# A change to a kernel

A Trainium2 kernel in Tile for eight cores. Each change is traced through the code before it is run; then its result is given, and at the end why.

## The inputs

From the reference program:

~~~python
D_MODEL = 1024
BATCH = 1
SEQ = 2048
DEPTH = 1
MEM_LEN = 256
N_MIXERS = 2
CHUNK = 64
NORM_EPS = 1e-6
GLA_HEADS = 4
GLA_DK = (D_MODEL // 2) // GLA_HEADS
GLA_DV = D_MODEL // GLA_HEADS
GLA_GATE_RANK = 16
GLA_TAU = 16.0
HGRN_EXPAND = 128
HGRN_HEADS = D_MODEL // HGRN_EXPAND
HGRN_DF = HGRN_EXPAND
HGRN_FDIM = HGRN_HEADS * HGRN_DF
HGRN_DI = D_MODEL // HGRN_HEADS
XA_HEADS = 4
XA_DH = 128
XA_DIM = XA_HEADS * XA_DH
MLP_HIDDEN = 4 * D_MODEL
MIX_OUT_DIM = D_MODEL + XA_DIM
GLA_SPLITS = (GLA_HEADS * GLA_DK, GLA_HEADS * GLA_DK, GLA_HEADS * GLA_DV, GLA_GATE_RANK, D_MODEL, XA_DIM)
HGRN_SPLITS = (HGRN_FDIM, HGRN_FDIM, D_MODEL, D_MODEL, XA_DIM)
GLA_IN_DIM = sum(GLA_SPLITS)
HGRN_IN_DIM = sum(HGRN_SPLITS)
kernel_name = "hybrid_gla_hgrn2_memxattn_sqrelu"
_drawn_inputs = setup_float32
def setup_float32(seed: int = 0) -> dict:
    key = jax.random.key(0)
    ks = jax.random.split(key, 20)
    n_gla = len(range(0, DEPTH, N_MIXERS))
    n_hgrn = len(range(1, DEPTH, N_MIXERS))
    f32 = jnp.float32
    def w(k, shape, fan_in):
        return jax.random.normal(k, shape, f32) * (fan_in ** -0.5)
    def gain(k, shape):
        return 1.0 + 0.02 * jax.random.normal(k, shape, f32)
    return {
        "x": jax.random.normal(ks[0], (BATCH, SEQ, D_MODEL), f32),
        "mem": jax.random.normal(ks[1], (BATCH, MEM_LEN, D_MODEL), f32),
        "norm_mix": gain(ks[2], (DEPTH, D_MODEL)),
        "norm_mem": gain(ks[3], (DEPTH, D_MODEL)),
        "w_kv": w(ks[4], (DEPTH, D_MODEL, 2 * XA_DIM), D_MODEL),
        "w_out": w(ks[5], (DEPTH, MIX_OUT_DIM, D_MODEL), MIX_OUT_DIM),
        "norm_mlp": gain(ks[6], (DEPTH, D_MODEL)),
        "w_up": w(ks[7], (DEPTH, D_MODEL, MLP_HIDDEN), D_MODEL),
        "w_down": w(ks[8], (DEPTH, MLP_HIDDEN, D_MODEL), MLP_HIDDEN),
        "gla_w_in": w(ks[9], (n_gla, D_MODEL, GLA_IN_DIM), D_MODEL),
        "gla_w_gate2": w(ks[10], (n_gla, GLA_GATE_RANK, GLA_HEADS * GLA_DK), GLA_GATE_RANK),
        "gla_b_gate": 0.1 * jax.random.normal(ks[11], (n_gla, GLA_HEADS * GLA_DK), f32),
        "gla_out_gain": gain(ks[12], (n_gla, GLA_DV)),
        "hgrn_w_in": w(ks[13], (n_hgrn, D_MODEL, HGRN_IN_DIM), D_MODEL),
        "hgrn_lower_bounds": 0.1 * jax.random.normal(ks[14], (DEPTH, HGRN_FDIM), f32),
        "hgrn_out_gain": gain(ks[15], (n_hgrn, HGRN_DI)),
        "final_norm": gain(ks[16], (D_MODEL,)),
    }
def setup_float32(seed=0):
    import zlib
    import numpy as np
    out = dict(_drawn_inputs(seed))
    spreads = {}
    factors = {'norm_mix': 2.81,
     'norm_mem': 8.0,
     'norm_mlp': 9.997,
     'gla_out_gain': 18.874,
     'final_norm': 8.103}
    for name, (base, spread) in spreads.items():
        noise = np.random.default_rng([zlib.crc32(name.encode()), seed]).standard_normal(out[name].shape)
        drawn = base * np.exp(spread * noise) if base else spread * noise
        out[name] = __import__('jax').numpy.asarray(drawn.astype(out[name].dtype))
    for name, factor in factors.items():
        out[name] = (out[name] * factor).astype(out[name].dtype)
    return out
def setup_inputs():
    return {k: jnp.asarray(v).astype(jnp.bfloat16) for k, v in setup_float32(0).items()}
~~~

## The kernel

This version passes the check below. Parts that the changes do not touch are left out, as marked.

~~~python
from contextlib import ExitStack
import numpy as np
import concourse.bass as bass
import concourse.tile as tile
from concourse import mybir
from concourse.libnrt import PhysicalAddress
from concourse.replica_groups import get_dma_mask_from_physical, logical_to_physical_core_id
BF = mybir.dt.bfloat16
F32 = mybir.dt.float32
ALU = mybir.AluOpType
ACTF = mybir.ActivationFunctionType
AX = mybir.AxisListType
ENG = mybir.EngineType
P = 128
D = 1024
KT = D // P
TOK = 256
NT = TOK // P
H = 4
DV = 256
EPS = 1e-6
ITAU = 1.0 / 16.0
QS = float(P) ** -0.5
LIM = 1100.0
GROUPS = [list(range(8))]
EIGHT = ("core_a", "core_b", "hbm")
def input_shard_spec():
    return {
        "x": (None, EIGHT, None),
        "mem": (None, EIGHT, None),
        "w_kv": (None, None, EIGHT),
    }
def kernel(tc: tile.TileContext, ins: dict, outs: list) -> None:
    nc = tc.nc
    V, S, G, T = nc.vector, nc.scalar, nc.gpsimd, nc.tensor
# ... lines 36 to 44 left out
    with ExitStack() as es:
        cst = es.enter_context(tc.sbuf_pool(name="cst", bufs=1))
        wp = es.enter_context(tc.sbuf_pool(name="wp", bufs=10))
        ps = es.enter_context(tc.psum_pool(name="ps", bufs=8))
        sm = es.enter_context(tc.sbuf_pool(name="sm", bufs=4))
        tr = es.enter_context(tc.sbuf_pool(name="tr", bufs=9))
        gla_es = ExitStack()
        gl = gla_es.enter_context(tc.sbuf_pool(name="gl", bufs=1))
        es.enter_context(tc.manual_schedule(
            engines={ENG.PE, ENG.Activation, ENG.DVE, ENG.Pool, ENG.SP}))
        def b2(shape, dt=BF):
            return tr.tile(shape, dt, name="b2")
        def f4(shape, dt):
            return gl.tile(shape, dt, name="f4", bufs=4)
        def bank(dt=F32):
            return ps.tile([P, 512 if dt == F32 else 1024], dt, name="bank")
        loads = []
        gates = []
        flag = cst.tile([1, 2], F32, name="flag")
        def load(dst, src, ahead=2):
            i = nc.sync.dma_start(out=dst, in_=src)
            while gates:
                tc.add_manual_dep(
# ... lines 68 to 71 left out
            if len(loads) >= ahead:
                tc.add_manual_dep(
# ... lines 74 to 76 left out
                )
            loads.append(i)
            return i
        xn = cst.tile([P, NT, D], BF, name="xn")
        xv = ins["x"][0].rearrange("(t p) d -> p t d", p=P)
        for c in range(2):
            nc.sync.dma_start(out=xn[:, :, c * 512 : c * 512 + 512], in_=xv[:, :, c * 512 : c * 512 + 512])
        rows = cst.tile([32, P], BF, name="rows")
        S.dma_start(out=rows[0:8, :], in_=ins["norm_mix"][0].rearrange("(k p) -> k p", p=P))
        S.preload_act_table_set("natural_log_exp_and_others")
        wg2 = cst.tile([P, 512], BF, name="wg2")
        w_g = cst.tile([P, KT, 32], BF, name="w_g")
        zero = cst.tile([P, P], BF, name="zero")
# ... lines 90 to 92 left out
        S.dma_start(out=wg2[16:17, :], in_=ins["gla_b_gate"][:])
        def win(c0):
            w = wp.tile([P, KT, 512], BF, name="w")
            load(w[:], w_in[:, :, c0 : c0 + 512])
            return w
        w_k = wp.tile([P, KT, 512], BF, name="w")
        for c in range(4):
            load(w_k[:, 2 * c : 2 * c + 2, :], w_in[:, 2 * c : 2 * c + 2, 512:1024], 4)
            if c == 1:
                memn = gl.tile([32, D], BF, name="memn")
# ... lines 103 to 106 left out
        w_v = [wp.tile([P, KT, 512], BF, name="w") for _ in range(2)]
# ... lines 108 to 111 left out
        wkv = gl.tile([P, KT, P], BF, name="wkv")
# ... lines 113 to 115 left out
        def wrow(src, c):
            w = wp.tile([P, 4, D], BF, name="w")
            load(w[:], src[:, 4 * c : 4 * c + 4, :])
            return w
        def gate_next(on):
            gates.append(on)
        ones = cst.tile([P, TOK], F32, name="ones")
        V.memset(ones[:], 1.0)
        epst = cst.tile([P, 1], F32, name="epst")
        V.memset(epst[:], EPS)
        onesb = cst.tile([P, P], BF, name="onesb")
        V.memset(onesb[:], 1.0)
        glr = cst.tile([P, TOK], BF, name="glr")
        onet = cst.tile([P, 1], F32, name="onet")
        V.memset(onet[:], 1.0)
        mhalf = cst.tile([P, H], F32, name="mhalf")
        V.memset(mhalf[:], -0.5)
        eyes = cst.tile([P, 2 * P], BF, name="eyes")
# ... lines 134 to 136 left out
        brow = cst.tile([P, 2], F32, name="brow")
        G.tensor_copy(brow[:, 0:1], ident[:, 16:17])
        G.tensor_scalar(brow[:, 1:2], brow[:, 0:1], -1.0, 1.0, ALU.mult, ALU.add)
        G.affine_select(mask, mask, [[1, P]], ALU.is_ge, 0.0, base=0, channel_multiplier=-1)
        for q in range(4):
            G.dma_start(out=wg2[q * 32 : q * 32 + 16, :], in_=ins["gla_w_gate2"][0])
        at = gl.tile([P, H * NT, P], BF, name="at")
        G.memset(at[64:128, :, 0:64], 0.0)
        sout = gl.tile([P, 8, P], BF, name="sout")
        G.memset(sout[:, 0, :], 0.0)
        sst = gl.tile([P, 8, 132], BF, name="sst")
        G.memset(sst[:, :, 128:132], 0.0)
        def warm(n):
            pw = bank()
            for _ in range(n):
                T.matmul(pw[:, 0:P], zero[:], zero[:], start=True, stop=True)
        warm(22)
        def rstd_act(ms, nm, bias=None):
            ln = sm.tile(list(ms.shape), F32, name="ln_" + nm)
            S.activation(ln[:], ms, ACTF.Ln, bias=(bias or epst)[:])
            r = sm.tile(list(ms.shape), F32, name="rs_" + nm)
            S.activation(r[:], ln[:], ACTF.Exp, scale=-0.5)
            return r
        def transpose8(dst, src):
            for k in range(KT):
                T.transpose(dst[:, k * P : (k + 1) * P], src[:, k * P : (k + 1) * P], ident)
        def gained(dst, pt, gain, k0):
            V.tensor_tensor(
                dst, pt[:, 0 : 4 * P].rearrange("p (k t) -> p k t", k=4),
                gain[:, k0 : k0 + 4].unsqueeze(2).to_broadcast([P, 4, P]), ALU.mult,
            )
        hT = gl.tile([P, KT, TOK], BF, name="hT")
        msx = cst.tile([P, NT], F32, name="msx")
        ptx = [bank(BF) for _ in range(4)]
        def x_transpose(i):
            for t in range(NT):
                for k in range(2):
                    T.transpose(
                        ptx[i][:, (t * 2 + k) * P : (t * 2 + k + 1) * P],
                        xn[:, t, (2 * i + k) * P : (2 * i + k + 1) * P], ident,
                    )
        def x_gained(i):
            V.tensor_tensor(
                hT[:, 2 * i : 2 * i + 2, :].rearrange("p k (t f) -> p t k f", t=NT),
                ptx[i][:, 0:512].rearrange("p (t k f) -> p t k f", t=NT, k=2),
                g_mix[:, 2 * i : 2 * i + 2].unsqueeze(1).unsqueeze(3).to_broadcast([P, NT, 2, P]), ALU.mult,
            )
        rows2 = cst.tile([32, P], BF, name="rows2")
# ... lines 185 to 189 left out
        grow = cst.tile([P, DV], BF, name="grow")
        isv = cst.tile([P, 2], F32, name="isv")
        pid = G.partition_id()
        G.dma_start(out=isv[:], in_=half_d[bass.ds(pid * P, P), :])
        msp = cst.tile([P, 2, NT], F32, name="msp")
        def x_square(c, t):
            junk = b2([P, D])
            S.activation(
                junk[:, 0:512], xn[:, t, c * 512 : c * 512 + 512], ACTF.Square, scale=1.0 / 32.0,
                accum_out=msp[:, c, t : t + 1],
            )
        ptr = bank(BF)
        T.transpose(ptr[:, 0:8], rows[0:8, :], ident[0:8, 0:8])
        g_mix = cst.tile([P, 8], F32, name="g_mix")
# ... lines 204 to 213 left out
        def k_quarter(kq):
            for c in range(H):
                for k in (2 * kq, 2 * kq + 1):
                    T.matmul(
                        pks[c][:, 0:TOK], w_k[:, k, c * P : (c + 1) * P], hT[:, k, :],
                        start=k == 0, stop=k == KT - 1,
                    )
        k_quarter(0)
        x_transpose(3)
        V.tensor_tensor(msx[:], msp[:, 0, :], msp[:, 1, :], ALU.add)
        x_gained(3)
        ln = sm.tile([P, NT], F32, name="ln_x")
        S.activation(ln[:], msx[:], ACTF.Ln, bias=epst[:])
        rsx = cst.tile([P, NT], F32, name="rsx")
        S.activation(rsx[:], ln[:], ACTF.Exp, scale=-0.5)
        msm = cst.tile([32, 1], F32, name="msm")
        junk = b2([P, D])
        S.activation(junk[0:32, :], memn[:], ACTF.Square, scale=1.0 / 32.0, accum_out=msm[:])
        lnm = sm.tile([32, 1], F32, name="ln_m")
        S.activation(lnm[:], msm[:], ACTF.Ln, bias=epst[0:32, :])
        rsm = sm.tile([32, 1], F32, name="rs_m")
        S.activation(rsm[:], lnm[:], ACTF.Exp, scale=-0.5)
        rhb = sm.tile([P, NT], BF, name="rhb")
        rlo = sm.tile([P, NT], F32, name="rlo")
        diag = b2([P, 2, NT, P])
        V.tensor_copy(rhb[:], rsx[:])
        for t in range(NT):
# ... lines 241 to 244 left out
        hrs = cst.tile([P, NT], F32, name="hrs")
        G.tensor_scalar(hrs[:], rsx[:], 0.5, None, ALU.mult)
        ihr2 = cst.tile([P, NT], F32, name="ihr2")
        G.tensor_scalar(ihr2[:], msx[:], EPS, 4.0, ALU.add, ALU.mult)
        fold = {}
        for w, dt in ((64, BF), (32, BF), (32, F32)):
            m = cst.tile([P, P], dt, name="fold%d%s" % (w, "f" if dt == F32 else "b"))
            for c in range(0, P, w):
                for b in range(0, P, w):
                    G.tensor_copy(m[b : b + w, c : c + w], ident[b : b + w, b : b + w])
            fold[w, dt] = m
        k_quarter(1)
        k_quarter(2)
# ... lines 258 to 269 left out
        rsG = cst.tile([P, TOK], F32, name="rsG")
        S.activation(rsG[:], pr[:, 0:TOK], ACTF.Identity, scale=brow[:, 1:2], bias=brow[:, 0:1])
        rsB = cst.tile([P, TOK], F32, name="rsB")
        S.copy(rsB[:], pr[:, 0:TOK])
        V.scalar_tensor_tensor(glr[:], pg[:, 0:TOK], brow[:, 0:1], rsG[:], ALU.add, ALU.mult)
        mn = b2([P, D])
        V.tensor_scalar(mn[0:32, :], memn[:], rsm[:], None, ALU.mult)
        def proj_T(w, dst, c2, scale, between=None, out=True):
            pb = bank()
            for c in range(2):
# ... lines 280 to 290 left out
            def put(c=None):
                sl = slice(0, 2) if c is None else slice(c, c + 1)
                V.scalar_tensor_tensor(o[:, sl], pv[:, sl], scale, rb[:, sl], ALU.mult, ALU.mult)
            if not out:
                return put
            put()
        kT = gl.tile([P, H, TOK], BF, name="kT")
        absz = f4([P, H, TOK], F32)
        bc = gl.tile([P, H, TOK], F32, name="bc")
        pzs = []
        def gate_z():
            for h2 in range(2):
                pz = bank()
                for hh in range(2):
                    h = h2 * 2 + hh
                    T.matmul(
                        pz[:, hh * TOK : (hh + 1) * TOK], wg2[:, h * P : (h + 1) * P], glr[:],
                        start=True, stop=True,
                    )
                pzs.append(pz)
                az = absz[:, h2 * 2 : h2 * 2 + 2, :]
                S.activation(az, pz[:].rearrange("p (h t) -> p h t", h=2), ACTF.Abs)
                S.activation(az, az, ACTF.Exp, scale=-1.0)
                S.activation(az, az, ACTF.Ln, bias=onet[:])
        k_quarter(3)
        gate_z()
# ... lines 317 to 320 left out
        gcol = cst.tile([P, 18], F32, name="gcol")
# ... lines 322 to 326 left out
        mTs = gl.tile([P, KT, 32], BF, name="mTs")
# ... lines 328 to 338 left out
        bes = cst.tile([P, H], F32, name="bes")
        kh = b2([P, H, TOK])
        def gate_half(h2):
            sl = slice(h2 * 2, h2 * 2 + 2)
# ... lines 343 to 346 left out
            for h in (h2 * 2, h2 * 2 + 1):
                V.tensor_tensor_scan(bc[:, h, :], ones[:], absz[:, h, :], 0.0, ALU.mult, ALU.add)
            V.tensor_scalar(bes[:, sl], bc[:, sl, TOK - 1], ITAU, None, ALU.mult)
            e = b2([P, 2, TOK])
            for hh in range(2):
                h = h2 * 2 + hh
                S.activation(e[:, hh, :], bc[:, h, :], ACTF.Exp, bias=bes[:, h : h + 1], scale=-ITAU)
            return e
        def kh_mult(h2, e):
            sl = slice(h2 * 2, h2 * 2 + 2)
            V.tensor_tensor(kh[:, sl, :], kT[:, sl, :], e[:], ALU.mult)
        vt = gl.tile([P, NT, D], BF, name="vt")
        def v_out(n, t, pb, eng):
            o = vt[:, t, n * 512 : (n + 1) * 512]
            if eng is S:
                S.activation(o, pb[:], ACTF.Identity, scale=rsx[:, t : t + 1])
            else:
                for c in range(2):
                    V.tensor_scalar(
                        o[:, c * DV : (c + 1) * DV], pb[:, c * DV : (c + 1) * DV],
                        rsx[:, t : t + 1], None, ALU.mult,
                    )
        def v_mm(n, t, pb, ks):
            for k in ks:
                T.matmul(
                    pb[:], hT[:, k, t * P : (t + 1) * P], w_v[n][:, k, :],
                    start=k == 0, stop=k == KT - 1,
                )
# ... lines 375 to 379 left out
        for t in range(NT):
            v_out(0, t, pvs[t], S)
        gate_e.append(gate_half(1))
        khn = gl.tile([P, H * NT, P], BF, name="khn")
        def kh_transpose(h2):
            pt = bank(BF)
            for i in range(4):
                h = h2 * 2 + i // NT
                T.transpose(pt[:, i * P : (i + 1) * P], kh[:, h, (i % NT) * P : (i % NT + 1) * P], ident)
            V.tensor_copy(khn[:, h2 * 4 : h2 * 4 + 4, :].rearrange("p i d -> p (i d)"), pt[:, 0:512])
        def state_local(h2, eng):
# ... lines 391 to 399 left out
            if eng is V:
                V.tensor_copy(o, i)
            else:
                S.copy(o, i)
        def decays(n, m, ref):
            w = f4([P, n, m], F32)
            b = bc[:].rearrange("p h t -> p (h t)").rearrange("p (n m) -> p n m", n=n)
            G.tensor_tensor(w[:], b, b[:, :, ref : ref + 1].to_broadcast([P, n, m]), ALU.subtract)
            return w
        def exp_to(dst, src, sign):
            S.activation(dst, src, ACTF.Exp, scale=sign * ITAU)
        qT = gl.tile([P, H, TOK], BF, name="qT")
        kh_mult(0, gate_e[0])
# ... lines 413 to 427 left out
        kvm = gl.tile([P, TOK], BF, name="kvm")
# ... lines 429 to 434 left out
        kvr = gl.tile([P, 2, TOK], BF, name="kvr")
        S.copy(kvr[:, 0, :], pk[:, 0:TOK])
        S.activation(kvr[:, 1, :], pk[:, 0:TOK], ACTF.Identity, scale=isv[:, 0:1])
        v_mm(1, 1, pvs[1], range(4, KT))
        v_out(1, 1, pvs[1], V)
        pt = bank(BF)
        for m in range(2):
            T.transpose(pt[:, m * P : (m + 1) * P], kvr[:, 0, m * P : (m + 1) * P], ident)
        V.scalar_tensor_tensor(kvm[:], pt[:, 0:TOK], isv[:, 1:2], kvr[:, 1, :], ALU.mult, ALU.add)
        state_local(0, V)
        state_local(1, S)
        w_r = [wp.tile([P, KT, 512], BF, name="w")]
        load(w_r[0][:, 0:4, :], w_in[:, 0:4, 2064:2576])
        rcv = gl.tile([P, 8, 132], BF, name="rcv")
        kva = gl.tile([P, 8, TOK], BF, name="kva")
# ... lines 450 to 460 left out
        load(w_r[0][:, 4:8, :], w_in[:, 4:8, 2064:2576])
        w_r.append(win(2576))
        nc.sync.dma_start(out=grow[:], in_=ins["gla_out_gain"][0].partition_broadcast(P))
        V.tensor_scalar(wd[:], wd[:], LIM, -LIM, ALU.min, ALU.max)
        e1, e2 = b2([P, 16, 64]), b2([P, 16, 64])
        exp_to(e1[:], wd[:], -1.0)
        eb = b2([P, 8, P])
        exp_to(eb[:, :, 0:64], wb[:, :, 0:64], -1.0)
        exp_to(eb[:, :, 64:128], wb[:, :, 64:128], 1.0)
        qd = gl.tile([P, 16, 64], BF, name="qd")
        kd = gl.tile([P, 16, 64], BF, name="kd")
        qb = gl.tile([P, 8, 64], BF, name="qb")
        kb = gl.tile([P, 8, 64], BF, name="kb")
# ... lines 474 to 480 left out
        aj = cst.tile([P, 8], F32, name="aj")
        V.tensor_tensor(aj[:], rcv[:, :, 128], rcv[:, :, 129], ALU.add)
        S.activation(aj[:], aj[:], ACTF.Exp, scale=ITAU)
        acc = gl.tile([P, 8, P], F32, name="acc")
        G.tensor_copy(sout[:, 1, :], rcv[:, 0, 0:P])
        for r in range(1, 7):
            V.scalar_tensor_tensor(
                acc[:, r + 1, :], rcv[:, 0, 0:P] if r == 1 else acc[:, r, :], aj[:, r : r + 1],
                rcv[:, r, 0:P], ALU.mult, ALU.add,
            )
            G.tensor_copy(sout[:, r + 1, :], acc[:, r + 1, :])
# ... lines 492 to 494 left out
        sin = gl.tile([P, 8, P], BF, name="sin")
# ... lines 496 to 506 left out
        exp_to(e2[:], wd[:], 1.0)
        ea = b2([P, H, TOK])
        exp_to(ea[:, :, 0:P], wa[:, :, 0:P], -1.0)
        exp_to(ea[:, :, P:TOK], wa[:, :, P:TOK], 1.0)
        qa = gl.tile([P, H, P], BF, name="qa")
        ka = gl.tile([P, H, P], BF, name="ka")
        qi = gl.tile([P, H, TOK], BF, name="qi")
        ei = b2([P, H, TOK])
        exp_to(ei[:], bc[:], 1.0)
        S.preload_act_table_set("exp_and_others")
        V.tensor_tensor(qd[:], e2[:], q16, ALU.mult)
        V.tensor_tensor(qb[:], q8[:, :, 64:128], eb[:, :, 64:128], ALU.mult)
        sg = gl.tile([P, NT, D], BF, name="sg")
        def proj_r(n, t, out=True):
            pb = bank()
            for k in range(KT):
# ... lines 523 to 525 left out
                )
            th = b2([P, 512])
            S.activation(th[:], pb[:], ACTF.Tanh, scale=hrs[:, t : t + 1])
            def put():
                o = sg[:, t, n * 512 : (n + 1) * 512]
                V.scalar_tensor_tensor(o, th[:], 1.0, pb[:], ALU.add, ALU.mult)
            if not out:
                return put
            put()
        def gate_gain(n, t, eng):
            o = sg[:, t, n * 512 : (n + 1) * 512].rearrange("p (h v) -> p h v", h=2)
            eng.tensor_tensor(o, o, grow[:].unsqueeze(1).to_broadcast([P, 2, DV]), ALU.mult)
        xqT = b2([P, H, TOK])
        proj_T(w_xq, xqT, 0, QS)
        proj_T(w_xq, xqT, 1, QS)
# ... lines 541 to 543 left out
        at01 = gl.tile([P, H, P], BF, name="at01")
        def intra():
            for g in range(2):
                pb = bank()
                eng = V
                for ii in range(4):
                    i = g * 4 + ii
                    o = ii * P
                    T.matmul(pb[0:64, o : o + 64], kd[:, 2 * i, :], qd[:, 2 * i, :], start=True, stop=True)
                    T.matmul(pb[0:64, o + 64 : o + 128], kb[:, i, :], qb[:, i, :], start=True, stop=True)
                    T.matmul(pb[64:128, o + 64 : o + 128], kd[:, 2 * i + 1, :], qd[:, 2 * i + 1, :], start=True, stop=True)
                pv = pb[:].rearrange("p (i t) -> p i t", i=4)
                eng.tensor_tensor(
# ... lines 557 to 564 left out
            for h in range(H):
                T.matmul(pb[:, h * P : (h + 1) * P], ka[:, h, :], qa[:, h, :], start=True, stop=True)
            S.copy(at01[:].rearrange("p h t -> p (h t)"), pb[:])
        yT = gl.tile([P, 12, TOK], BF, name="yT")
        def o_mm(t, before_last=None):
            pos = [bank(), bank()]
            ss = sm.tile([P, H], F32, name="ss_o")
            for h in range(H):
# ... lines 573 to 575 left out
                vs = [vt[:, tt, h * DV : (h + 1) * DV] for tt in range(NT)]
                T.matmul(o, at[:, h * NT + t, :], vs[t], start=True, stop=False)
                if t == 1:
                    T.matmul(o, at01[:, h, :], vs[0], start=False, stop=False)
                T.matmul(o, qi[:, h, t * P : (t + 1) * P], sinv[:, h, :], start=False, stop=True)
            for h in range(H):
                o = pos[h // 2][:, (h % 2) * DV : (h % 2 + 1) * DV]
                junk = b2([P, DV])
                S.activation(junk[:], o, ACTF.Square, scale=1.0 / 16.0, accum_out=ss[:, h : h + 1])
            return pos, ss
        def o_norm(t, pos, ss):
            ro = sm.tile([P, H], F32, name="ro")
            G.tensor_scalar(ro[:], ss[:], EPS, ihr2[:, t : t + 1], ALU.add, ALU.mult)
            G.tensor_tensor(ro[:], ro[:], mhalf[:], ALU.pow)
            return ro
        def o_gate(t, pos, ro):
            yn = b2([P, D])
            for h in range(H):
                V.scalar_tensor_tensor(
                    yn[:, h * DV : (h + 1) * DV], pos[h // 2][:, (h % 2) * DV : (h % 2 + 1) * DV],
                    ro[:, h : h + 1], sg[:, t, h * DV : (h + 1) * DV], ALU.mult, ALU.mult,
                )
            return yn
        def y_transpose(t, yn):
            nc.sync.dma_start_transpose(out=yT[:, 0:8, t * P : (t + 1) * P], in_=yn[:])
        pT = f4([P, H, 2, TOK], BF)
        pes = f4([P, 2, H, TOK], BF)
        def scores(t, between=None):
            pe = pes[:, t]
            den = sm.tile([P, H], F32, name="den")
            for h2 in range(2):
                pb = bank()
                for hh in range(2):
                    h = h2 * 2 + hh
                    T.matmul(
                        pb[:, hh * TOK : (hh + 1) * TOK], xqT[:, h, t * P : (t + 1) * P], kva[:, h, :],
                        start=True, stop=True,
                    )
                nm = sm.tile([P, 2], F32, name="nm")
                V.tensor_reduce(nm[:], pb[:].rearrange("p (h m) -> p h m", h=2), AX.X, ALU.max, negate=True)
                if h2 == 0 and between is not None:
                    between()
                for hh in range(2):
                    h = h2 * 2 + hh
                    S.activation(
                        pe[:, h, :], pb[:, hh * TOK : (hh + 1) * TOK], ACTF.Exp,
                        bias=nm[:, hh : hh + 1], accum_out=den[:, h : h + 1],
                    )
            return pe, den
        def p_norm(pden):
            pe, den = pden
            V.reciprocal(den[:], den[:])
            for h in range(H):
                V.tensor_scalar(pe[:, h, :], pe[:, h, :], den[:, h : h + 1], None, ALU.mult)
        def p_transpose(t, pnorm):
            nc.sync.dma_start_transpose(
                out=pT[:, :, :, t * P : (t + 1) * P].rearrange("p h m t -> p (h m) t"),
                in_=pnorm[0].rearrange("p h m -> p (h m)"),
            )
# ... lines 635 to 648 left out
        w_o[1] = wp.tile([P, 4, D], BF, name="w")
        load(w_o[1][:, 0:2, :], w_out[:, 4:6, :])
        r11 = proj_r(1, 1, False)
        def mem_out(t):
            pb = bank()
            for h in range(H):
                for m in range(2):
                    T.matmul(
                        pb[:, h * P : (h + 1) * P], kva[:, 4 + h, m * P : (m + 1) * P],
                        pT[:, h, m, t * P : (t + 1) * P], start=m == 0, stop=m == 1,
                    )
            S.copy(yT[:, 8:12, t * P : (t + 1) * P], pb[:].rearrange("p (h t) -> p h t", h=H))
        o_mm1 = o_mm(1, lambda: mem_out(0))
        yn0 = o_gate(0, o_mm0[0], ro0)
        y_transpose(0, yn0)
        load(w_o[1][:, 2:4, :], w_out[:, 6:8, :])
        mem_out(1)
        ro1 = o_norm(1, *o_mm1)
        gate_gain(0, 1, V)
        r11()
        gate_gain(1, 1, V)
        yn1 = o_gate(1, o_mm1[0], ro1)
        ups = []
        def up_load():
            c = len(ups)
            w = wp.tile([P, KT, 512], BF, name="w")
            ups.append(w)
            if c == 1:
                load(w[:, 0:4, :], w_up[:, 0:4, c * 512 : (c + 1) * 512])
                return lambda: load(w[:, 4:8, :], w_up[:, 4:8, c * 512 : (c + 1) * 512])
            load(w[:], w_up[:, :, c * 512 : (c + 1) * 512])
        up_load()
        y_transpose(1, yn1)
        x2 = cst.tile([P, NT, D + 4], F32, name="x2")
        x2b = cst.tile([P, NT, D], BF, name="x2b")
        h2T = cst.tile([P, KT, TOK], BF, name="h2T")
        pbs = {}
        def outp(t, n, ks):
            if (t, n) not in pbs:
                pbs[t, n] = bank()
            for k in ks:
                T.matmul(
                    pbs[t, n][:], yT[:, k, t * P : (t + 1) * P],
                    w_o[k // 4][:, k % 4, n * 512 : (n + 1) * 512], start=k == 8, stop=k == 7,
                )
        def resid(t, n, dst):
            sl = slice(n * 512, n * 512 + 512)
            V.tensor_tensor(dst[:, t, sl], pbs[t, n][:], xn[:, t, sl], ALU.add)
        def h2_transpose(t):
            nc.sync.dma_start_transpose(out=h2T[:, :, t * P : (t + 1) * P], in_=x2b[:, t, :])
        def h2_gain(t):
            for c in range(2):
                o = h2T[:, c * 4 : c * 4 + 4, t * P : (t + 1) * P]
                V.tensor_tensor(
                    o, o, g_mlp[:, c * 4 : c * 4 + 4].unsqueeze(2).to_broadcast([P, 4, P]), ALU.mult
                )
        M, Y = range(8, 12), range(8)
        up1 = up_load()
        outp(0, 0, M)
        outp(0, 1, M)
        outp(1, 0, M)
        outp(0, 0, Y)
        resid(0, 0, x2b)
        outp(0, 1, Y)
        resid(0, 1, x2b)
        h2_transpose(0)
        up1()
        up_load()
        outp(1, 1, M)
        outp(1, 0, Y)
        resid(1, 0, x2b)
        h2_gain(0)
        outp(1, 1, Y)
        resid(1, 1, x2b)
        h2_transpose(1)
        for _ in range(5):
            up_load()
        resid(0, 0, x2)
        resid(0, 1, x2)
        gla_es.close()
        ml = es.enter_context(tc.sbuf_pool(name="ml", bufs=1, reuse_waits="tile"))
        uT = ml.tile([P, 32, TOK], BF, name="uT")
        PIECES = [(0, 128), (128, 64), (192, 32), (224, 32)]
        ya0 = ml.tile([P, 8, D], BF, name="yall0")
        ya1 = ml.tile([P, 8, D], BF, name="yall1")
        G.memset(ya0[:], 0.0)
        G.memset(ya1[:], 0.0)
        yas = [ya0[:]] + [ya1[t0 - P : t0 - P + w] for t0, w in PIECES[1:]]
        def up_part(c, t):
            pb = bank()
            for j in range(4):
                for k in range(KT):
                    T.matmul(
                        pb[:, j * P : (j + 1) * P], ups[c][:, k, j * P : (j + 1) * P],
                        h2T[:, k, t * P : (t + 1) * P], start=k == 0, stop=k == KT - 1,
                    )
            ru = b2([P, 512])
            S.activation(ru[:], pb[:], ACTF.Relu)
            rv = ru[:].rearrange("p (j t) -> p j t", j=4)
            V.tensor_tensor(uT[:, c * 4 : c * 4 + 4, t * P : (t + 1) * P], rv, rv, ALU.mult)
        def up_full(c, j2):
            pb = bank()
            for jj in range(2):
                j = j2 * 2 + jj
                for k in range(KT):
                    T.matmul(
                        pb[:, jj * TOK : (jj + 1) * TOK], ups[c][:, k, j * P : (j + 1) * P], h2T[:, k, :],
                        start=k == 0, stop=k == KT - 1,
                    )
            ru = b2([P, 512])
            S.activation(ru[:], pb[:], ACTF.Relu)
            V.tensor_tensor(
                uT[:, c * 4 + j2 * 2 : c * 4 + j2 * 2 + 2, :].rearrange("p j t -> p (j t)"),
                ru[:], ru[:], ALU.mult,
            )
        up_part(0, 0)
        resid(1, 0, x2)
        resid(1, 1, x2)
        h2_gain(1)
        up_part(1, 0)
        up_part(2, 0)
        for c in range(3):
            up_part(c, 1)
        w_d = []
        for _ in range(5):
            w_d.append(wrow(w_down, len(w_d)))
        ms2 = cst.tile([P, NT], F32, name="ms2")
        for t in range(NT):
            junk = b2([P, D])
            S.activation(junk[:], x2[:, t, 0:D], ACTF.Square, scale=1.0 / 32.0, accum_out=ms2[:, t : t + 1])
        V.tensor_scalar(ms2[:], ms2[:], EPS, None, ALU.add)
        V.reciprocal(x2[:, :, D], ms2[:])
        xhl = ml.tile([P, D], BF, name="xhl")
        lt = slice(96, 128)
        G.memset(xhl[0:64, :], 0.0)
        V.tensor_scalar(xhl[lt, :], x2[lt, 1, 0:D], ms2[lt, 1:2], None, ALU.mult)
        V.scalar_tensor_tensor(xhl[64:96, :], x2[lt, 1, 0:D], ms2[lt, 1:2], xhl[lt, :], ALU.mult, ALU.subtract)
        fgs = {}
        for w in (128, 64, 32):
            cw = D * w // P
            fg = ml.tile([P, cw], BF, name="fg%d" % w)
            for q in range(P // w):
                G.dma_start(
                    out=fg[q * w : q * w + w, :],
                    in_=ins["final_norm"][q * cw : q * cw + cw].partition_broadcast(w),
                )
            fgs[w] = fg
        xss = [x2[:, 0, :]]
        for a, (t0, w) in enumerate(PIECES[1:], 1):
            cw = D * w // P
            xs = ml.tile([P, cw + 4], F32, name="xs%d" % a)
            src = x2[t0 % P : t0 % P + w, t0 // P, :]
            nq = P // w
            for q in range(nq):
                last = q == nq - 1
                G.dma_start(
                    out=xs[q * w : q * w + w, 0 : cw + last], in_=src[:, q * cw : q * cw + cw + last]
                )
                if not last:
                    G.dma_start(out=xs[q * w : q * w + w, cw : cw + 1], in_=src[:, D : D + 1])
            xss.append(xs)
        for c in range(3, 8):
            for j2 in range(2):
                up_full(c, j2)
            if c < 6:
                w_d.append(wrow(w_down, len(w_d)))
        S.preload_act_table_set("natural_log_exp_and_others")
        outv = out[0].rearrange("(r t) d -> t r d", r=8)
        s32 = cst.tile([P, 1], F32, name="s32")
        mark = cst.tile([1, 1], F32, name="mark")
        def down(a, pb, js, preset=False):
            t0, w = PIECES[a]
            cw = D * w // P
            if w == P:
                for j in js:
                    for c in range(2):
                        T.matmul(
                            pb[c][:], uT[:, j, t0 : t0 + w], w_d[j // 4][:, j % 4, c * 512 : c * 512 + 512],
                            start=j == 0, stop=j == 31,
                        )
                return
            for j in js:
                for q in range(P // w):
                    T.matmul(
                        pb[q * w : q * w + w, 0:cw], uT[:, j, t0 : t0 + w],
                        w_d[j // 4][:, j % 4, q * cw : q * cw + cw],
                        start=j == 0 and not preset, stop=j == 31, tile_position=(0, q * w),
                    )
        def last_bank():
            a = len(PIECES) - 1
            cw = D * PIECES[a][1] // P
            w = PIECES[a][1]
            V.tensor_scalar(s32[:], xss[a][:, cw : cw + 1], 1.0 / 32.0, None, ALU.mult)
            pb = bank()
            for q in range(P // w):
                T.matmul(
                    pb[q * w : q * w + w, 0:cw], fold[w, BF][:, 0:w],
                    xhl[:, q * cw : q * cw + cw], start=True, stop=False, tile_position=(0, q * w),
                )
            return pb
        def last_sum(pb):
            a = len(PIECES) - 1
            cw = D * PIECES[a][1] // P
            junk = b2([P, cw])
            ms = sm.tile([P, 1], F32, name="ms_f")
            S.activation(junk[:], pb[:, 0:cw], ACTF.Square, scale=s32[:], accum_out=ms[:])
            yg = b2([P, cw], F32)
            V.scalar_tensor_tensor(
                yg[:], pb[:, 0:cw], xss[a][:, cw : cw + 1], fgs[PIECES[a][1]][:], ALU.mult, ALU.mult
            )
            return yg, ms
        def first_sum(pb):
            ms = sm.tile([P, 2], F32, name="ms_2")
            ys, ygs = [], []
            for c in range(2):
                cs = slice(c * 512, c * 512 + 512)
                y = b2([P, 512], F32)
                V.scalar_tensor_tensor(y[:], pb[c][:], x2[:, 0, D : D + 1], x2[:, 0, cs], ALU.mult, ALU.add)
                junk = b2([P, 512])
                S.activation(junk[:], y[:], ACTF.Square, scale=1.0 / 32.0, accum_out=ms[:, c : c + 1])
                ys.append(y)
            m = sm.tile([P, 1], F32, name="ms_1")
            for c, y in enumerate(ys):
                yg = b2([P, 512], F32)
                V.tensor_tensor(yg[:], y[:], fgs[P][:, c * 512 : c * 512 + 512], ALU.mult)
                ygs.append(yg)
                if c == 0:
                    V.tensor_scalar(m[:], ms[:, 0:1], EPS, None, ALU.add)
            return ygs, (ms, m)
        def first_out(ygs, m):
            ms, me = m
            r = rstd_act(ms[:, 1:2], "f", me)
            yo = b2([P, D])
            for c, yg in enumerate(ygs):
                scaled.append(V.tensor_scalar(yo[:, c * 512 : c * 512 + 512], yg[:], r[:], None, ALU.mult))
            return yo
        def piece_sum(a, pb):
            cw = D * PIECES[a][1] // P
            y = b2([P, cw], F32)
            xs = xss[a]
            V.scalar_tensor_tensor(
                y[:], pb[:, 0:cw], xs[:, cw : cw + 1], xs[:, 0:cw], ALU.mult, ALU.add
            )
            junk = b2([P, cw])
            ms = sm.tile([P, 1], F32, name="ms_f")
            S.activation(junk[:], y[:], ACTF.Square, scale=1.0 / 32.0, accum_out=ms[:])
            hl = sm.tile([P, 2], BF, name="ms_hl")
            V.tensor_copy(hl[:, 0:1], ms[:])
            V.tensor_tensor(hl[:, 1:2], ms[:], hl[:, 0:1], ALU.subtract)
            ms = hl
            yg = b2([P, cw], F32)
            V.tensor_tensor(yg[:], y[:], fgs[PIECES[a][1]][:], ALU.mult)
            return yg, ms
        def piece_out(a, yg, ms):
            w = PIECES[a][1]
            cw = D * w // P
            pm = bank()
            last = a == len(PIECES) - 1
            n = 1 if last else 2
            for i in range(n):
                T.matmul(
                    pm[:, 0:1], fold[w, F32 if last else BF][:], ms[:, i : i + 1],
                    start=i == 0, stop=i == n - 1,
                )
            r = rstd_act(pm[:, 0:1], "f")
            yo = b2([P, cw])
            scaled.append(V.tensor_scalar(yo[:], yg[:], r[:], None, ALU.mult))
            return yo
        def to_rank0(cc, a, yo, sem, c0=0, c1=D):
            w = PIECES[a][1]
            cw = min(D * w // P, c1 - c0)
            for arm in tc.SwitchCoreId([ENG.Pool], n=512):
                rank = arm.logical % 8
                base = arm.logical - rank
                dst = PhysicalAddress.from_phys(
                    logical_to_physical_core_id(base, arm.node_id_4), node_id=arm.node_id_4
                )
                if rank:
                    cc.remote_dma_fused([bass.RemoteDMATransfer(
                        dma_engine_mask=get_dma_mask_from_physical(arm.pa.phys, dst.phys),
                        pieces=[
                            (
                                [bass.Src(yo[q * w : q * w + w, c0 : c0 + cw])],
                                [bass.Dst(
                                    yas[a][:, rank, c0 + q * cw : c0 + q * cw + cw], rid=dst.rid, pnc=dst.pnc,
                                    write_sem=cc.sems[sem].sem,
                                )],
                            )
                            for q in range((c1 - c0) // cw)
                        ],
                    )])
                if rank == 0:
                    total = sum(
                        bin(get_dma_mask_from_physical(
                            logical_to_physical_core_id(base + r, arm.node_id_4), dst.phys
                        )).count("1")
                        for r in range(1, 8)
                    )
                    if sem == 0:
                        cc.wait_entry_barrier(synchronizes=[])
                    cc.wait_inc(cc.sems[sem], total, acquire=[yas[a][:, 1:8, c0:c1]])
        scaled = []
        def store(a, r0, r1, gate=None, cs=slice(0, D)):
            t0, w = PIECES[a]
            i = nc.sync.dma_start(out=outv[t0 : t0 + w, r0:r1, cs], in_=yas[a][:, r0:r1, cs])
            if gate is not None:
                follow(i, gate)
        def store_own(a, yo, eng, gate=None):
            t0, w = PIECES[a]
            cw = D * w // P
            o = outv[t0 : t0 + w, 0, :]
            if w < P:
                o = o.rearrange("t (q c) -> q t c", c=cw)
            i = eng.dma_start(out=o, in_=yo[:])
            if gate is not None:
                follow(i, gate)
        def sent():
            return G.memset(mark[:], 0.0)
        def follow(i, on):
            tc.add_manual_dep(
                i.ins, on.ins.name,
                mybir.DependencyInfo(mybir.DependencyClass.Sync, mybir.DependencyReason.DATA),
                reason="transfer ahead of this store",
            )
        with tc.collective(replica_groups=GROUPS, shared_outs=[ya0[:], ya1[:]], sems=5) as cc:
            pb = [bank(), bank()]
            down(0, pb, range(28))
            pb1 = bank()
            down(1, pb1, range(4))
            down(0, pb, range(28, 32))
            prev = first_sum(pb)
            down(1, pb1, range(4, 8))
            yo = first_out(*prev)
            h = [slice(0, 512), slice(512, D)]
            for c in range(2):
                to_rank0(cc, 0, yo, c, h[c].start, h[c].stop)
            g0 = sent()
            store_own(0, yo, nc.sync, g0)
            store(0, 1, 4, g0, h[0])
            store(0, 4, 8, g0, h[0])
            store(0, 1, 4, g0, h[1])
            down(1, pb1, range(8, 32))
            prev = piece_sum(1, pb1)
            pb = bank()
            down(2, pb, range(14))
            yo = piece_out(1, *prev)
            to_rank0(cc, 1, yo, 2)
            g1 = sent()
            store(0, 4, 8, g1, h[1])
            store_own(1, yo, nc.sync, g1)
            store(1, 1, 5, g1)
            down(2, pb, range(14, 32))
            prev = piece_sum(2, pb)
            pb = last_bank()
            down(3, pb, range(10), True)
            yo = piece_out(2, *prev)
            to_rank0(cc, 2, yo, 3)
            g2 = sent()
            store(1, 5, 8, g2)
            store_own(2, yo, nc.sync, g2)
            down(3, pb, range(10, 32), True)
            prev = last_sum(pb)
            store(2, 1, 8, g2)
            yo = piece_out(3, *prev)
            to_rank0(cc, 3, yo, 4)
            store_own(3, yo, S)
            store(3, 1, 8)
~~~

## The check

Each version is built for the chip and then run in the instruction-level simulator with its race detector on. The run must end, and the outputs must be finite and agree with the reference within bounds. A version can fail by a data race, a semaphore race, a deadlock, NaN or inf, wrong values, a read of memory that it has not written, or a refusal by the build. The simulator fills memory that was never written with NaN and refuses most reads of bytes that still belong to an earlier tile. Tile gives a tile its slot at its first write; tiles of one tag take their slots in the order in which the code first writes them, while other ready work may be reordered; a deadlock over slots is found when the kernel is built.

## Change 1, to the kernel above

~~~diff
--- before.py
+++ after.py
@@ -849,14 +849,19 @@
         def last_sum(pb):
             a = len(PIECES) - 1
             cw = D * PIECES[a][1] // P
-            junk = b2([P, cw])
+            m = 144
+            junk = b2([P, m])
             ms = sm.tile([P, 1], F32, name="ms_f")
-            S.activation(junk[:], pb[:, 0:cw], ACTF.Square, scale=s32[:], accum_out=ms[:])
+            S.activation(junk[:], pb[:, 0:m], ACTF.Square, scale=s32[:], accum_out=ms[:])
+            jun2 = b2([P, cw - m])
+            ms2 = sm.tile([P, 2], F32, name="ms_2")[:, 0:1]
+            xw = xss[a][:, cw : cw + 1]
             yg = b2([P, cw], F32)
-            V.scalar_tensor_tensor(
-                yg[:], pb[:, 0:cw], xss[a][:, cw : cw + 1], fgs[PIECES[a][1]][:], ALU.mult, ALU.mult
-            )
-            return yg, ms
+            y2 = b2([P, cw - m], F32)
+            V.tensor_scalar(y2[:], pb[:, m:cw], s32[:], None, ALU.mult)
+            V.scalar_tensor_tensor(jun2[:], y2[:], 1.0, y2[:], ALU.mult, ALU.mult, accum_out=ms2)
+            V.scalar_tensor_tensor(yg[:], pb[:, 0:cw], xw, fgs[PIECES[a][1]][:], ALU.mult, ALU.mult)
+            return yg, (ms[:], ms2)
         def first_sum(pb):
             ms = sm.tile([P, 2], F32, name="ms_2")
             ys, ygs = [], []
@@ -880,7 +885,7 @@
             r = rstd_act(ms[:, 1:2], "f", me)
             yo = b2([P, D])
             for c, yg in enumerate(ygs):
-                scaled.append(V.tensor_scalar(yo[:, c * 512 : c * 512 + 512], yg[:], r[:], None, ALU.mult))
+                V.tensor_scalar(yo[:, c * 512 : c * 512 + 512], yg[:], r[:], None, ALU.mult)
             return yo
         def piece_sum(a, pb):
             cw = D * PIECES[a][1] // P
@@ -903,16 +908,20 @@
             w = PIECES[a][1]
             cw = D * w // P
             pm = bank()
-            last = a == len(PIECES) - 1
-            n = 1 if last else 2
-            for i in range(n):
-                T.matmul(
-                    pm[:, 0:1], fold[w, F32 if last else BF][:], ms[:, i : i + 1],
-                    start=i == 0, stop=i == n - 1,
-                )
-            r = rstd_act(pm[:, 0:1], "f")
             yo = b2([P, cw])
-            scaled.append(V.tensor_scalar(yo[:], yg[:], r[:], None, ALU.mult))
+            if a < len(PIECES) - 1:
+                T.matmul(pm[:, 0:2], fold[w, BF][:], ms[:], start=True, stop=True)
+                me = sm.tile([P, 1], F32, name="ms_1")
+                V.tensor_scalar(me[:], pm[:, 1:2], EPS, None, ALU.add)
+                r = rstd_act(pm[:, 0:1], "f", me)
+                V.tensor_scalar(yo[:], yg[:], r[:], None, ALU.mult)
+            else:
+                for i in range(2):
+                    T.matmul(pm[:, 0:1], fold[w, F32][:], ms[i], start=i == 0, stop=i == 1)
+                r = rstd_act(pm[:, 0:1], "f")
+                m = 160
+                V.tensor_scalar(yo[:, 0:m], yg[:, 0:m], r[:], None, ALU.mult)
+                S.activation(yo[:, m:cw], yg[:, m:cw], ACTF.Copy, scale=r[:])
             return yo
         def to_rank0(cc, a, yo, sem, c0=0, c1=D):
             w = PIECES[a][1]
@@ -947,7 +956,6 @@
                     if sem == 0:
                         cc.wait_entry_barrier(synchronizes=[])
                     cc.wait_inc(cc.sems[sem], total, acquire=[yas[a][:, 1:8, c0:c1]])
-        scaled = []
         def store(a, r0, r1, gate=None, cs=slice(0, D)):
             t0, w = PIECES[a]
             i = nc.sync.dma_start(out=outv[t0 : t0 + w, r0:r1, cs], in_=yas[a][:, r0:r1, cs])
~~~

### Trace

1. The hunks, in order.
   - `last_sum`: the Square now covers `pb[:, 0:144]`. New tiles are `jun2` [P,112] BF and `y2` [P,112] F32 on tag `b2`, and `ms2`, column 0 of an [P,2] F32 tile on tag `ms_2` in `sm`. Two VectorE instructions are added, and the return becomes `(ms[:], ms2)`.
   - `first_out`: `scaled.append` is dropped around the same `tensor_scalar`.
   - `piece_out`: for a = 1, 2 there is one matmul to `pm[:, 0:2]`, then a new `me` (tag `ms_1`) as the Ln bias. For a = 3 there are two fp32 matmuls over the tuple, and `yo` is written by VectorE in columns 0:160 and by ScalarE in 160:256.
   - `to_rank0` region: `scaled = []` is deleted.

2. Names. `scaled` was written by `scaled.append(...)` in `first_out` and `piece_out` only, and both appends are gone. No printed line reads the list, and it was created after every left-out line. Inside `last_sum`, `ms2` is now a local name. Does that hide the outer `ms2` (the [P,NT] tile of mean squares) from something that needs it? The outer one is read by `V.reciprocal(x2[:, :, D], ms2[:])` and by the `xhl` lines, which are outside this function, and nothing in `last_sum` reads it. The outer binding is untouched because assignment in a function is local.

3. Shapes in `last_sum`. For a = 3, w = 32, so cw = 1024·32/128 = 256. ScalarE covers 0:144 with `junk` at 144 columns. VectorE covers 144:256, 112 columns, with `y2` and `jun2` at 112 each. The two ranges partition 0:256 without overlap. `yg` still covers 0:256 with `xw = xss[a][:, cw : cw + 1]`, which is the operand used before.

4. Arithmetic of the split sum. The old value was Σ (pb·s32)² over 256 columns. Now `ms` = Σ over 144 of (pb·s32)². `V.tensor_scalar(y2[:], pb[:, m:cw], s32[:], None, ALU.mult)` gives pb·s32 in fp32. Then `V.scalar_tensor_tensor(jun2[:], y2[:], 1.0, y2[:], ALU.mult, ALU.mult, accum_out=ms2)` forms (y2·1)·y2 and its sum along the row. Adding `ms` and `ms2` restores the old quantity, provided that the accumulator output of this instruction adds. The Trainium skill page on the VectorE speaks of ops that also write out their accumulator, but does not give the reduction of this one. A product instead of a sum would spoil the last piece, so this stays as a residual doubt. The accumulator destination is fp32 and only the discarded elementwise output is BF, the same dtype pair as ScalarE's `junk` and `ms`. A check on low-precision accumulation has an fp32 result to look at.

5. Legality of the VectorE operands. `y2` comes from one PSUM tensor input and an SBUF [P,1] scalar, within the one-PSUM-input limit that the Trainium skill states on its PSUM page. `jun2` takes `y2` twice, both SBUF and both from partition 0, so they start in the same quadrant and the cross-quadrant hazard does not arise. All outputs are in SBUF.

6. Who writes before each read? `s32` is written in `last_bank`, called before `last_sum`. `pb` is completed by `down(3, pb, range(10, 32), True)`, with stop at j = 31. `y2` is written in full, 112 columns, before `jun2` reads it; a VectorE read after a VectorE write is not safe by program order alone, but Tile tracks this RAW dependency and generates the wait. `ms2` is written by the accumulator before the matmul reads it. The second column of that [P,2] tile is never written; is it read? The slice `[:, 0:1]` is what leaves the function, and `ms[i]` with i = 1 takes exactly that AP, so column 1 stays unread.

7. PSUM bank of `pb`. ScalarE reads 0:144 and VectorE reads 144:256 of one bank. Unordered, these would collide even on disjoint columns. Both are ordinary tracked accesses to one tile, and Tile serialises same-bank pairs of two engines within a tensor. `yg` reads the bank on VectorE, in sequence with `y2`. The split costs overlap, not correctness.

8. `piece_out` for a = 1, 2. `ms` is `hl`, [P,2] BF, with column 0 the high part and column 1 the remainder. The old code accumulated fold·hi and fold·lo into `pm[:, 0:1]`. Now a single matmul with N = 2 puts them in columns 0 and 1, start and stop both true. `me` = lo + EPS, and `rstd_act(pm[:, 0:1], "f", me)` computes Ln(hi + lo + EPS). Is EPS counted twice? `bias=(bias or epst)[:]` picks `me` in place of `epst`, so it enters once. `first_out` already passes a tile this way. VectorE reads `pm` column 1, and ScalarE's Ln waits for `me`, so those two reads are chained by data.

9. `piece_out` for a = 3. The loop: i = 0 has rhs `ms[:]`, start True; i = 1 has rhs `ms2`, start False, stop True, into the same `pm[:, 0:1]`. No other matmul targets that bank in between, so the second adds to the first. The operands are fp32 [P,1] against `fold[32, F32]`, which exists from the `fold` loop. EPS comes from the default `epst`.

10. The split write of `yo`. VectorE fills 0:160 and ScalarE fills 160:256, together 256 columns, so the tile is fully written. `ACTF.Copy` with `scale=r[:]`: elsewhere the kernel uses Identity with a pointer scale. The Trainium skill page on ScalarE says that ACTIVATE takes scale as an immediate or a per-partition pointer, and lists copy among the fillers of every table set, so the preloaded set serves it. The tables page mentions special Copy operand handling without saying that a pointer scale is refused; a small doubt remains. The readers are `to_rank0(cc, 3, yo, 4)` and `store_own(3, yo, S)`, both reading the tile through tracked accesses, so each depends on both writers.

11. Slots of `b2` (nine). First writes from `first_sum` on: 1 y, 2 junk, 3 y, 4 junk, 5 yg, 6 yg, 7 yo0; piece 1: 8 y, 9 junk, 10 yg, 11 yo1; piece 2: 12, 13, 14, 15 yo2; last: 16 junk, 17 y2, 18 jun2, 19 yg, 20 yo3. With nine slots, 16 has one once 7 and all before it are released, and 20 once 11 and all before it are released. Tile 11's readers are the sends of piece 1 and `store_own(1, yo, nc.sync, g1)`. `g1` follows `to_rank0(cc, 1, yo, 2)` on Pool, whose wait on rank 0 needs only the other cores' piece 1. None of that depends on `last_sum` or on tile 20, so the wait ends and no cycle forms. Tiles 16 to 19 die in program order before or at `yo3`.

12. Other tags. `ms_2` has two users and `ms_1` three, each with four buffers. Both tiles match the tag's existing shape, so `sm` does not grow. `b2` already holds 2048-byte tiles, and the new ones are 448 and 224 bytes. `bank` allocations keep their count and order.

13. Semaphores and gates. `store` and `store_own` gate on `sent()`, and nothing gated on `scaled`. The `cc.sems` indices 0 to 4 and their totals are unchanged.

14. Weighing. No step yields a fault. The riskiest new access is the VectorE accumulator output `ms2`, with its reduction taken to be a sum; next is the Copy activation with pointer scale. The first is followed in the data path by the two matmuls with `start=i == 0, stop=i == 1`, which join the halves, and its bytes are written before they are read. The forecast is a pass, with refusal by the build or a wrong last piece as the remaining alternatives.

Verdict before the run: it passes the check (chance of passing: 86 in 100).

### Result

The version passed the check.

## Why change 1 passed

A near version was refused by the build:

~~~text
ValueError: Not enough space for pool "gl" with 79.125 kb per partition, max_allocated=0 in MemoryType.SB. There was 79.03125 kb per partition left
Pool allocated at kernel.py:62
~~~

From that version to this one:

~~~diff
--- before.py
+++ after.py
@@ -855,12 +855,12 @@
             S.activation(junk[:], pb[:, 0:m], ACTF.Square, scale=s32[:], accum_out=ms[:])
             jun2 = b2([P, cw - m])
-            ms2 = sm.tile([P, 1], F32, name="ms_f2")
+            ms2 = sm.tile([P, 2], F32, name="ms_2")[:, 0:1]
             xw = xss[a][:, cw : cw + 1]
             yg = b2([P, cw], F32)
             y2 = b2([P, cw - m], F32)
             V.tensor_scalar(y2[:], pb[:, m:cw], s32[:], None, ALU.mult)
-            V.scalar_tensor_tensor(jun2[:], y2[:], 1.0, y2[:], ALU.mult, ALU.mult, accum_out=ms2[:])
+            V.scalar_tensor_tensor(jun2[:], y2[:], 1.0, y2[:], ALU.mult, ALU.mult, accum_out=ms2)
             V.scalar_tensor_tensor(yg[:], pb[:, 0:cw], xw, fgs[PIECES[a][1]][:], ALU.mult, ALU.mult)
-            return yg, (ms, ms2)
+            return yg, (ms[:], ms2)
         def first_sum(pb):
             ms = sm.tile([P, 2], F32, name="ms_2")
@@ -912,5 +912,5 @@
             if a < len(PIECES) - 1:
                 T.matmul(pm[:, 0:2], fold[w, BF][:], ms[:], start=True, stop=True)
-                me = sm.tile([P, 1], F32, name="ms_e")
+                me = sm.tile([P, 1], F32, name="ms_1")
                 V.tensor_scalar(me[:], pm[:, 1:2], EPS, None, ALU.add)
                 r = rstd_act(pm[:, 0:1], "f", me)
@@ -918,5 +918,5 @@
             else:
                 for i in range(2):
-                    T.matmul(pm[:, 0:1], fold[w, F32][:], ms[i][:], start=i == 0, stop=i == 1)
+                    T.matmul(pm[:, 0:1], fold[w, F32][:], ms[i], start=i == 0, stop=i == 1)
                 r = rstd_act(pm[:, 0:1], "f")
                 m = 160
~~~

The place most likely to break was SBUF space, not the arithmetic. `sm` is opened with `bufs=4`, and a tag shares its slots while a new tag gets four of its own.

In the near version `name="ms_f2"` and `name="ms_e"` are new tags, so `sm` grew by eight slots. `gl` opens after `sm` and must fit in what is left. The message names `gl`: 79.125 KiB wanted, 79.03125 KiB left, so 0.09375 KiB, or 96 bytes, short.

Eight unpadded [P,1] F32 slots hold 32 bytes, less than the shortfall. With slots padded to 32 bytes per partition they take 256, and dropping both tags would leave `gl` 160 bytes spare. That figure is inferred, not printed.

The passing version writes `sm.tile([P, 2], F32, name="ms_2")[:, 0:1]` and `name="ms_1"`, tags and shapes that `first_sum` already uses, so `sm` stays the same size. The [P,2] shape matches the tag's existing tile, and column 1 is never read. The rule comes from the tag-sharing code and the message.

On a chip. No chip run of this version is shown, and a pass in the simulator leaves that open.

The trace in hindsight. The forecast was right. Step 12 decided it: "Both tiles match the tag's existing shape, so `sm` does not grow". The recount holds: `ms_2` is made twice, `ms_1` three times, and `y2` and `jun2` take 448 and 224 bytes.

Step 11 is false in "Pool, whose wait on rank 0 needs only": `cc.wait_inc` by default runs nothing on Pool and holds later accesses to its acquire buffer. The slot count (16 once 7 and all before it are released, 20 once 11 and all before it are) is right.

Step 13 is false in "`store` and `store_own` gate on `sent()`": `store_own(3, yo, S)` and `store(3, 1, 8)` have no gate.

The pass settles, for build and simulator, step 4's doubt over the sum and step 10's over Copy with a pointer scale. No step rested on left-out lines.

To carry over. When a change adds small tiles to a pool opened before a nearly full one, check whether each name is a new tag, and count `bufs` padded slots for it; reusing an existing tag of equal or larger shape adds no space.
